# A change to a kernel

A Trainium2 kernel in raw Bass. Each change is traced through the code before it is run; then its result is given, and at the end why.

## The inputs

From the reference program:

~~~python
D_MODEL = 1024
BATCH = 1
SEQ = 512
DEPTH = 1
MLSTM_HEADS = 4
MLSTM_HEAD_DIM = D_MODEL // MLSTM_HEADS
MLSTM_WIDTH = MLSTM_HEADS * MLSTM_HEAD_DIM
MLSTM_CONV = 4
MLSTM_CHUNK = 128
ATTN_GROUPS = ((128, 1), (512, 4), (2048, 16))
ATTN_HEADS_PER_GROUP = 8
ATTN_HEAD_DIM = 64
ATTN_N_GROUPS = len(ATTN_GROUPS)
ATTN_HEADS = ATTN_N_GROUPS * ATTN_HEADS_PER_GROUP
ATTN_WIDTH = ATTN_HEADS * ATTN_HEAD_DIM
ATTN_OUT = ATTN_HEADS_PER_GROUP * ATTN_HEAD_DIM
ATTN_BLOCK = 128
N_BUCKETS = 32
MAX_DISTANCE = 2048
D_FF = -(-8 * D_MODEL // (3 * 256)) * 256
EPS = 1e-6
IN_SIZES = (MLSTM_WIDTH, MLSTM_WIDTH, MLSTM_WIDTH, 2 * MLSTM_HEADS, MLSTM_WIDTH,
            ATTN_WIDTH, ATTN_WIDTH, ATTN_WIDTH, 2 * D_MODEL)
IN_WIDTH = sum(IN_SIZES)
GLA_HEADS = 4
GLA_DK = 128
GLA_DV = 256
GLA_GATE_RANK = 16
GLA_TAU = 16.0
GLA_CHUNK = 64
NSA_HEADS = 8
NSA_GROUPS = 2
NSA_REP = NSA_HEADS // NSA_GROUPS
NSA_DH = 64
NSA_CMP_LEN = 32
NSA_CMP_STRIDE = 16
NSA_SLC_LEN = 64
def setup_inputs(seed=0):
    out = dict(first_inputs(seed))
    for name, value in second_inputs(seed + 1).items():
        if name != "x":
            out[name + "_2"] = value
    return out
def setup_inputs(seed=0):
    import zlib
    import numpy as np
    out = dict(_drawn_inputs(seed))
    spreads = {}
    factors = {'conv_b': 5.586, 'mlstm_norm_g': 4.632, 'nsa_cmp_pe_k_2': 29.98, 'norm_ffn_g': 3.435}
    for name, (base, spread) in spreads.items():
        noise = np.random.default_rng([zlib.crc32(name.encode()), seed]).standard_normal(out[name].shape)
        drawn = base * np.exp(spread * noise) if base else spread * noise
        out[name] = jnp.asarray(drawn.astype(out[name].dtype))
    for name, factor in factors.items():
        out[name] = (out[name] * factor).astype(out[name].dtype)
    return out
~~~

## The kernel

This version passes the check below. Parts that the changes do not touch are left out, as marked.

~~~python
import numpy as np
import concourse.bass as bass
from concourse import mybir
from contextlib import ExitStack
D = 1024
S = 512
DFF = 2816
NR = 3
NW = 3
FFN_PARTS = [(0, 8), (8, 16), (16, 22)]
EPS = 1e-6
NEG = -1e30
# ... lines 13 to 21 left out
_at = 0
for _name, _n in [("ident", 128), ("big", 128), ("mean", 128), ("sel", 512), ("ba", 512), ("bc", 124),
                  ("m01", 124), ("glam", 128), ("unfold", 128), ("strip", 4),
                  ("residue", 4)]:
# ... lines 26 to 31 stand in the diff
        u.append((name, j, k0, k))
    def ffn(sfx):
        for a, b in FFN_PARTS:
            for t in range(a, b):
                add("gate" + sfx, t)
# ... lines 37 to 61 left out
        add("gb", j)
    for j in range(8):
        add("pb", j, 0, 4)
    for j in range(8):
# ... lines 66 to 84 stand in the diff
    for j in range(8):
        add("mn", j)
    for j in range(8):
        add("pn", j, 0, 4)
# ... lines 89 to 99 left out
SB = [2, 3, 4]
OB = 7
NSA_PARTS = [(0, (0, 1)), (3, (0,)), (3, (1,)), (2, (0,)), (2, (1,)), (1, (0, 1))]
def unit_of(name, j=0, k0=0):
    return AT[(name, j, k0)]
class Signal:
    def __init__(self, sem, reached, by=1):
        self.sem, self.reached, self.by, self.n = sem, reached, by, 0
    def next(self, *name):
        self.n += self.by
        self.named(*name)
        return self.sem, self.by
    def named(self, *name):
        assert self.reached.setdefault(name, (self.sem, self.n)) == (self.sem, self.n), name
# ... lines 114 to 116 left out
    def wait_ge(self, sem, value):
        if sem is not None and self.passed.get(id(sem), 0) < value:
            self.passed[id(sem)] = value
            self.eng.wait_ge(sem, value)
# ... lines 121 to 123 left out
class Order:
    def __init__(self):
        self.ring, self.taken, self.turn = [0, 1, 2, 3], 0, 0
        self.holder, self.bank, self.before, self.later = {}, {}, {}, []
        self.turns_apart = False
    def hold(self, bank, *key):
        self.bank[key], self.before[key] = bank, self.holder.get(bank)
        self.holder[bank] = key
# ... lines 132 to 134 left out
    def turn_bank(self, *key):
        self.hold(5 + self.turn % 2, *key)
        self.turn += 1
    def none(self, *a):
        pass
    start = load = split = products = evict = after = fold = spread = none
    ones = gates_1 = gates_2 = bias_vector = store_vectors = gate_columns = none
# ... lines 142 to 149 stand in the diff
class Fill:
    def __init__(self, e, work, points):
        self.e, self.work, self.points = e, list(work), points
        self.total, self.q, self.acc, self.done = 4 * sum(isinstance(x, int) for x in self.work), 0, 0, 0
    def step(self):
        e = self.e
        while self.work:
            it = self.work[0]
            if isinstance(it, int):
                if self.q < 4:
                    quarter(e, it, self.q)
                    if self.q == 3:
# ... lines 162 to 178 stand in the diff
        for _ in range(n):
            self.step()
            self.done += 1
    def __call__(self, w=1):
        self.acc += w * self.total / self.points
        while self.done < int(self.acc + 1e-6):
            self.step()
            self.done += 1
    def drain(self, last=False):
        while self.work:
            self.step()
        if last:
            flush_all(self.e)
def flush(e, turns=True):
    for _ in range(len(e.later)):
        what, i, part = e.later.pop(0)
        if what == "unit":
            name = UNITS[i][0]
            if name in TOKENS and part == 1:
                if not turns:
                    e.later.append((what, i, part))
                    continue
                e.turn_bank("tokens", i)
            e.after(i, part)
            if part < PARTS[name]:
                e.later.append(("unit", i, part + 1))
        elif what == "decay":
            e.decay(i, part)
            if part < 2:
                e.later.append(("decay", i, part + 1))
        elif what == "log_sigmoids":
            e.log_sigmoids_end()
            e.decay(0, 0)
            e.later.append(("decay", 0, 1))
        elif what == "final":
            e.final_norm(i)
            if i < 7:
                e.later.append(("final", i + 1, 1))
def flush_all(e):
    while e.later:
        flush(e)
# ... lines 220 to 235 left out
def unit(e, i):
    nk = UNITS[i][3]
    ahead(e, i)
    e.sum_bank("sum", i)
    if nk == 6:
        e.products(i, range(6))
    else:
        e.products(i, range(nk // 2))
        flush(e)
        e.products(i, range(nk // 2, nk))
    flush(e)
    evict(e, i)
def lead(e, a, norm, last=True):
# ... lines 249 to 288 left out
def mlstm(e):
# ... lines 290 to 304 left out
    e.ring = [0, 1]
    at = 7
    for h in range(4):
        n = 8 if h < 3 else 11
        fill = Fill(e, range(at, at + n), 15)
# ... lines 310 to 329 left out
        fill.drain(h == 3)
# ... lines 331 to 334 left out
def attention_blocks(e):
    items = [(hp, b) for hp in range(4) for b in range(4)]
    at, e.turns_apart = unit_of("qa", 1), True
    for m, (hp, b) in enumerate(items):
        if b == 0:
            n = 9 if hp < 3 else 8
            fill = Fill(e, range(at, at + n), 4 if hp < 3 else 7)
            at += n
        if hp and b == 0:
            fill.quarters(2)
            e.hold(OB, "pv", hp - 1, 3)
            e.attention_out(hp - 1, 3)
        fill(0.5)
        if hp and b == 0:
            e.choose_strips(hp - 1)
# ... lines 350 to 355 stand in the diff
        if hp and b == 0:
            e.hold(4, "unfolded", hp - 1)
            e.unfold(hp - 1)
        if hp and b == 1:
            merge(e, hp - 1)
        if b:
            e.hold(OB, "pv", hp, b - 1)
            e.attention_out(hp, b - 1)
# ... lines 364 to 370 stand in the diff
    e.hold(4, "unfolded", 3)
    e.unfold(3)
    e.hold(OB, "pv", 3, 3)
    e.attention_out(3, 3)
    fill()
    merge(e, 3)
    fill.drain(True)
# ... lines 378 to 384 left out
    e.ring = [0, 1, 2, 3]
# ... lines 386 to 391 left out
    e.ring = [0, 1]
# ... lines 393 to 395 left out
    e.ring = [0, 1, 2, 3]
# ... lines 397 to 401 left out
def ffn(e, sfx, norm):
    e.enter_ffn(sfx)
    at = unit_of("gate" + sfx)
    for a, b in FFN_PARTS:
# ... lines 406 to 409 left out
        for i in range(at, at + n + 8):
            unit(e, i)
        at += n + 8
def gla(e):
    e.enter_gla()
    at = unit_of("small2")
    lead(e, at, "n3")
    for h in range(4):
# ... lines 418 to 467 stand in the diff
    items = [(i, *x) for i in range(4) for x in [(), *NSA_PARTS]]
    fill = Fill(e, range(at, at + 24), len(items) + 1.5)
    def ask(it):
        for hd in (0, 1):
            e.hold(SB[hd], "nqk", it, hd)
# ... lines 473 to 490 left out
    for m, it in enumerate(items):
# ... lines 492 to 509 left out
    fill.drain(True)
    e.split_yn(3)
    e.ring = [0, 1, 2, 3]
# ... lines 513 to 540 left out
def build(nc, xT_d, wst_d, con_d, col_d, relb_d, oh_d, wa2_d, w1_d, w2_d, out_d, scr_d):
# ... lines 542 to 547 left out
    with ExitStack() as ctx:
# ... lines 549 to 561 left out
        PS = ctx.enter_context(nc.psum_tensor("PS", [128, 8, 512], f32))
# ... lines 563 to 568 left out
        def signal(name, by=1):
# ... lines 570 to 572 left out
        def at(*name):
            return reached[name] if counted else reached.get(name, (None, 0))
# ... lines 575 to 581 left out
        pe_done = {n: signal("pe_" + n) for n in ("norm", "mlstm", "attn", "gla", "nsa")}
        act_done = {n: signal("act_" + n) for n in ("norm", "mlstm", "attn", "ffn", "gla", "nsa")}
        dve_done = {n: signal("dve_" + n) for n in ("norm", "mlstm", "attn", "ffn", "gla", "nsa")}
        pool_done = {n: signal("pool_" + n) for n in ("norm", "mlstm", "ffn", "gla")}
# ... lines 586 to 589 left out
        wa2_in, w1_in, w2_in = signal("wa2_in", 16), signal("w1_in", 16), signal("w2_in", 16)
        out_done = [signal(f"out_done{i}", 16) for i in range(2)]
        V = A = T = G = S = Mute()
        def f(ap):
            return ap.bitcast(f32)
        def col(name, j=0, p0=0, p1=128, n=1):
            return COL[p0:p1, COLS[name] + j:COLS[name] + j + n]
# ... lines 597 to 600 left out
        def ident(n=128):
            return con("ident", 0, n, 0, n)
        def part(a, n):
            assert a + n <= 20224
            return AR[:, a:a + n]
        def parts(a, *sizes):
            out = []
            for n in sizes:
                out.append(part(a, n))
                a += n
            return out
        def heads_of(ap, t=4):
            return ap.rearrange("p (t e) -> p t e", t=t)
# ... lines 614 to 633 left out
        ST = [stats[:, 48 * i:48 * i + 48].rearrange("p (x k b i) -> p x k b i", x=3, k=2, b=4) for i in range(2)]
# ... lines 635 to 637 left out
        gb3 = SLOT[0][:, 0:4096].rearrange("p (j t) -> p j t", j=8)
        sgt = SS[0][:, 0:512]
        EB0, EB1, ENB0, ENB1, EKD0, EKD1, NQ0, NQ1, NQ2, NQ3, NKC, NVC, NKS, NKW, NVS, NVW = parts(0, *[512] * 16)
        EB, ENB, EKD, NQ = [EB0, EB1], [ENB0, ENB1], [EKD0, EKD1], [NQ0, NQ1, NQ2, NQ3]
# ... lines 642 to 651 stand in the diff
        kcT, vcs = part(2080, 32), part(2112, 128)
        ZZ, EE = [EB[0]] + NQ[0:3], [ENB[0], NKS, NKW, NVS]
        glam = con("glam").bitcast(i32)
        glam4 = bass.AP(glam.tensor, glam.offset, [list(glam.ap[0]), [0, 4], [1, 128]])
        NPC, Sc, nst = parts(0, 1024, 248, 64)
# ... lines 657 to 721 left out
        class Sync(Order):
            def start(s):
# ... lines 724 to 728 left out
                S.dma_start(C[:, :], con_d).then_inc(*con_in.next("con"))
                S.dma_start(tab[0:32, :], relb_d).then_inc(*table_in.next("tab"))
                S.dma_start(oh[0:33, :], oh_d).then_inc(*table_in.next("oh"))
                s.load(3)
                s.load(4)
            def load(s, i):
                name, j, k0, nk = UNITS[i]
                if i >= NR:
                    sp.wait_ge(*at("lo", i - NR))
                d = S.dma_start(RAW[:, i % NR, 0:nk * 128], wst_d[i, :, 0:nk * 128])
                d.then_inc(*raw_in[i % NR].next("raw", i))
            def store_vectors(s):
                sp.wait_ge(*at("free", "vector", 2))
                d = S.dma_start(scr_d.rearrange("g h i -> h g i"), vecs[0:24, :].rearrange("p (g i) -> p g i", g=3))
                d.then_inc(*vector_out.next("vectors"))
            def enter_attention(s):
                sp.wait_ge(*at("vectors"))
                sp.wait_ge(*at("summed", 3, 3))
            def load_bias(s, hp):
                if hp > 1:
                    sp.wait_ge(*at("free", "qk", hp - 2, 3, 0))
                for i in (0, 1):
                    for g, a, n in ((2, 0, 128), (1, 128, 128), (0, 256, 256)):
                        src = bass.AP(scr_d.tensor, scr_d.offset + (g * 32 + 2 * hp + i) * 384, [[1, 128], [1, n]])
                        d = S.dma_start(BI[hp % 2][:, 512 * i + a:512 * i + a + n], src)
                        d.then_inc(*bias_in[hp % 2].next("bias", hp, i, g))
            def attention_softmax(s, hp, b):
                if b == 3 and hp < 2:
                    s.load_bias(hp + 2)
            def enter_gla(s):
# ... lines 759 to 769 stand in the diff
                    S.dma_start(out_d[:, j, :], XT[:, j, :]).then_inc(*out_done[0].next("out", j))
            def finish(s):
                sp.wait_ge(*at("out", 6))
                sp.wait_ge(*at("out", 7))
        class Tensor(Order):
            def free(s, *key):
                if s.before[key]:
                    pe.wait_ge(*at("free", *s.before[key]))
            def products(s, i, ks):
# ... lines 779 to 781 left out
                for k in ks:
# ... lines 783 to 790 left out
                    if k == nk - 1:
                        m.then_inc(*unit_sum.next("unit", i))
            def fold(s, norm):
# ... lines 794 to 802 left out
                t.then_inc(*pe_done["norm"].next("folded", norm))
# ... lines 804 to 918 left out
            def attention_out(s, hp, b):
# ... lines 920 to 924 left out
                blocks = [(0, 0, b - 1, b > 0, False), (0, 128, b, b == 0, True), (1, 256, b, True, False),
# ... lines 926 to 931 left out
                t.then_inc(*pe_done["attn"].next("pv", hp, b))
            def unfold(s, hp):
# ... lines 934 to 936 left out
                t.then_inc(*pe_done["attn"].next("unfolded", hp))
            def shares(s, hp):
                pe.wait_ge(*at("share", hp))
                for x in (0, 1):
# ... lines 941 to 947 left out
                    t.then_inc(*pe_done["attn"].next("shared", hp, x))
            def log_sigmoids(s):
                pe.wait_ge(*at("wa2"))
                pe.wait_ge(*at("alpha"))
                for h in range(4):
# ... lines 953 to 955 left out
                    t.then_inc(*pe_done["gla"].next("ls_sum", h))
            def gla_scores(s, h):
                b = s.bank["attn", h]
                s.free("attn", h)
                pe.wait_ge(*at("free", "sum", unit_of("gq", h)))
                pe.wait_ge(*at("free", "sum", unit_of("gk", h)))
                for t_ in range(4):
                    o = t_ * 128
# ... lines 964 to 1010 stand in the diff
                t.then_inc(*pe_done["gla"].next("hidden"))
            def compress_out(s):
                b = s.bank["compressed",]
                s.free("compressed")
                pe.wait_ge(*at("w2"))
                pe.wait_ge(*at("free", "compress"))
                for g in (0, 1):
                    T.matmul(PS[64 * g:64 * g + 64, b, 0:31], w2s[0:64, 0:64], hid[0:64, 31 * g:31 * g + 31], start=True,
                             stop=True)
                for g in (0, 1):
                    t = T.matmul(PS[0:31, b, 128 + 64 * g:192 + 64 * g], hid[64:128, 31 * g:31 * g + 31],
                                 w2s[64:128, 192:256], start=True, stop=True)
                t.then_inc(*pe_done["gla"].next("compressed"))
            def nsa_scores(s, it):
                i, n, branches = it
                W = 128 * (n + 1)
                pe.wait_ge(*at("free", "sum", unit_of("kw")))
# ... lines 1028 to 1034 left out
                t.then_inc(*pe_done["nsa"].next("scored", it))
            def few_scores(s, it):
                pe.wait_ge(*at("free", "sum", unit_of("kw")))
                pe.wait_ge(*at("free", "compressed"))
# ... lines 1039 to 1045 left out
                t.then_inc(*pe_done["nsa"].next("scored", it))
            def nsa_turn(s, it, hd):
# ... lines 1048 to 1053 left out
                t.then_inc(*pe_done["nsa"].next("p_turned", it, hd))
# ... lines 1055 to 1084 left out
        class Scalar(Order):
# ... lines 1086 to 1203 left out
            def split_ya(s, h):
                for j in (0, 1):
                    act.wait_ge(*at("free", "hm", h, j))
                    t = A.activation(AH[:, 2 * h + j, :], ya[j], ACT.Copy, scale=1.0)
                    t.then_inc(*act_done["mlstm"].next("ya", "hi", 2 * h + j))
            def attention_softmax(s, hp, b):
                act.wait_ge(*at("max", hp, b))
                for i in (0, 1):
                    for x, a in ((0, score_column(b)), (2, 256)):
                        P = SS[b % 2][:, 512 * i + a:512 * i + (512 if x else 256)]
                        t = A.activation(P, P, ACT.Exp, bias=ST[hp % 2][:, x, 0, b, i:i + 1],
                                         accum_out=ST[hp % 2][:, x, 1, b, i:i + 1])
                t.then_inc(*act_done["attn"].next("p", hp, b))
            def attention_turn(s, hp, b, i):
                if i:
# ... lines 1219 to 1221 left out
                    t.then_inc(*act_done["attn"].next("free", "turn", hp, b, i))
            def attention_out(s, hp, b):
# ... lines 1224 to 1226 left out
                t.then_inc(*act_done["attn"].next("free", "pv", hp, b))
            def unfold(s, hp):
                act.wait_ge(*at("below", hp))
                A.activation(e_x, e_x, ACT.Exp).then_inc(*act_done["attn"].next("weight", hp))
            def split_yb(s, hp):
                act.wait_ge(*at("yb", hp))
                t = A.activation(AH[:, hp, :], yb, ACT.Copy, scale=1.0)
                t.then_inc(*act_done["attn"].next("yb", "hi", hp))
            def log_sigmoids(s):
                for h in range(4):
                    act.wait_ge(*at("ls_abs", h))
                    A.activation(EE[h], EE[h], ACT.Exp, scale=-1.0).then_inc(*act_done["gla"].next("ls_exp", h))
                for h in range(4):
                    act.wait_ge(*at("ls_exp", h))
                    t = A.activation(EE[h], EE[h], ACT.Ln, bias=col("one"))
                    t.then_inc(*act_done["gla"].next("ls_ln", h))
            def decay(s, h, p):
                z, e, w = EB[h % 2], ENB[h % 2], EKD[h % 2]
                if p == 0:
                    act.wait_ge(*at("scan", h))
                    A.activation(z, w, ACT.Exp, scale=1.0 / 16).then_inc(*act_done["gla"].next("decay_q", h))
                    A.activation(e, w, ACT.Exp, scale=-1.0 / 16).then_inc(*act_done["gla"].next("decay_k", h))
# ... lines 1249 to 1259 stand in the diff
                    t = A.activation(HH[:, 2 * h + j, :], yf[j], ACT.Copy, scale=1.0)
                    t.then_inc(*act_done["gla"].next("yg", "hi", 2 * h + j))
            def compress(s):
                act.wait_ge(*at("hidden"))
                t = A.activation(th3[:, 0:62], PS[:, s.bank["compress",], 0:62], ACT.Tanh, scale=0.5)
                t.then_inc(*act_done["gla"].next("hidden_tanh"))
            def nsa_softmax(s, it):
# ... lines 1267 to 1269 left out
                for hd in (0, 1):
# ... lines 1271 to 1273 left out
                    t.then_inc(*act_done["nsa"].next("p", it, hd))
            def few_softmax(s, it):
                act.wait_ge(*at("below", it))
                A.activation(Sc, Sc, ACT.Exp).then_inc(*act_done["nsa"].next("p", it))
            def nsa_turn(s, it, hd):
                n = len(it[2]) * (it[1] + 1) * 128
                if hd == 0:
                    act.wait_ge(*at("p_turned", it, hd))
                    t = A.activation(NPT[:, 0:n], PS[:, s.bank["nturn", it, hd], 0:n], ACT.Copy, scale=1.0)
                    t.then_inc(*act_done["nsa"].next("free", "nturn", it, hd))
            def few_turn(s, it, hd):
# ... lines 1285 to 1287 left out
                t.then_inc(*act_done["nsa"].next("free", "nturn", it, hd))
            def keep_yn(s, i):
                act.wait_ge(*at("pv", i))
                t = A.activation(NQ[i], PS[:, s.bank["npv", i], :], ACT.Copy, scale=1.0)
                t.then_inc(*act_done["nsa"].next("free", "npv", i))
            def split_yn(s, j):
                act.wait_ge(*at("free", "npv", j))
                act.wait_ge(*at("unit", unit_of("pg", 7)))
                t = A.activation(HH[:, j, :], NQ[j], ACT.Copy, scale=1.0)
                t.then_inc(*act_done["nsa"].next("yn", "hi", j))
# ... lines 1298 to 1306 left out
        class Vector(Order):
# ... lines 1308 to 1364 left out
            def evict(s, i):
# ... lines 1366 to 1385 left out
                elif name in ("pa", "pg"):
                    gate = unit_of({"pa": "ga", "pg": "mg"}[name], j)
# ... lines 1388 to 1391 left out
                elif name in ("pb", "pn"):
                    gate, M = (unit_of("gb", j), MG3) if name == "pb" else (unit_of("mn", j), NM3)
# ... lines 1394 to 1400 left out
                elif name == "out":
                    dve.wait_ge(*at("unit", i))
# ... lines 1403 to 1406 left out
                elif name in ("up", "up2"):
                    x, XH, XL = ("f", HH, HL) if name == "up" else ("f2", AH, AL)
                    a, p = j // 8 * 8, ffn_tile(name, j, 2)
                    dve.wait_ge(*at("unit", i))
# ... lines 1411 to 1413 left out
                elif name == "down":
                    last = unit_of("down", j, k0 - 8) if k0 else unit_of("out", j)
                    dve.wait_ge(*at("unit", i))
                    dve.wait_ge(*at("free", "sum", last))
# ... lines 1418 to 1421 left out
                elif name == "down2":
                    dve.wait_ge(*at("unit", i))
# ... lines 1424 to 1432 left out
                elif name == "gv":
                    s.scaled(i, vtm).then_inc(*bank_read.next(*free))
                elif name == "gq":
                    dve.wait_ge(*at("unit", i))
                    dve.wait_ge(*at("eb", j))
                    t = V.scalar_tensor_tensor(out=qe[j % 2], in0=src, scalar=float(128 ** -0.5), in1=EB[j % 2],
                                               op0=ALU.mult, op1=ALU.mult)
                    t.then_inc(*bank_read.next(*free))
                elif name == "gk":
# ... lines 1442 to 1448 stand in the diff
                elif name == "gr":
                    s.scaled(i, rr[:, j % 2 * 512:j % 2 * 512 + 512]).then_inc(*bank_read.next(*free))
                elif name == "nq":
                    s.scaled(i, NQ[j], scale=0.125).then_inc(*bank_read.next(*free))
                elif name in ("kc", "vc", "ks", "kw"):
                    dst = {"kc": NKC, "vc": NVC, "ks": NKS, "kw": NKW}[name]
                    s.scaled(i, dst).then_inc(*bank_read.next(*free))
                elif name in ("vs", "vw"):
                    s.scaled(i, vtm).then_inc(*bank_read.next(*free))
# ... lines 1458 to 1476 left out
            def after(s, i, p):
# ... lines 1478 to 1487 left out
                elif name in ("om", "ga", "gb", "mg", "mn"):
                    x = gate_tile(i)
                    dve.wait_ge(*at("tanh", i))
                    V.tensor_scalar(x, x, 0.5, 0.5, ALU.mult, ALU.add).then_inc(*dve_done["attn"].next("gate", i))
# ... lines 1492 to 1494 left out
                elif name == "gr":
# ... lines 1496 to 1498 left out
                    t.then_inc(*dve_done["gla"].next("gate", i))
# ... lines 1500 to 1504 left out
                    s.kept(i, name, j)
            def kept(s, i, name, j):
                if name == "va":
                    s.slot_free(j % 4)
# ... lines 1509 to 1517 stand in the diff
            def ones(s):
                for v in hv:
                    t = V.memset(heads_of(v)[:, :, 256:257], 1.0)
                t.then_inc(*dve_done["mlstm"].next("ones"))
                V.memset(tab[32:33, :], NEG).then_inc(*dve_done["mlstm"].next("neg"))
            def gates_1(s):
# ... lines 1524 to 1526 left out
                V.tensor_scalar(r0, r0, col("bif", 0, 0, 4), None, ALU.add, ALU.bypass).then_inc(
                    *dve_done["mlstm"].next("gate_i2"))
                dve.wait_ge(*at("free", "sum", 2))
                V.tensor_scalar(r1, r1, col("bif", 1, 0, 4), None, ALU.add, ALU.bypass).then_inc(
# ... lines 1531 to 1651 left out
                V.tensor_tensor(norm_x, t_x[:, 0:8], t_x[:, 8:16], ALU.add).then_inc(*dve_done["attn"].next("whole", hp))
# ... lines 1653 to 1669 left out
                V.tensor_tensor(yb, yb, OT[:, 0, :], ALU.add).then_inc(*dve_done["attn"].next("yb", hp))
                s.rest_of("yb", AH, AL, hp, yb)
            def enter_gla(s):
                V.memset(reset, 1.0).then_inc(*dve_done["gla"].next("reset_1"))
                dve.wait_ge(*at("reset_1"))
                V.memset(reset.rearrange("p (n c) -> p n c", c=64)[:, :, 0:1], 0.0).then_inc(
                    *dve_done["gla"].next("reset"))
            def log_sigmoids(s):
                for h in range(4):
                    dve.wait_ge(*at("ls_sum", h))
                    t = V.tensor_scalar(ZZ[h], PS[:, s.bank["ls", h], :], col("balpha", h), None, ALU.add, ALU.bypass)
                    t.then_inc(*dve_done["gla"].next("free", "ls", h))
                    dve.wait_ge(*at("free", "ls", h))
                    t = V.scalar_tensor_tensor(out=EE[h], in0=ZZ[h], scalar=-1.0, in1=ZZ[h], op0=ALU.mult, op1=ALU.max)
                    t.then_inc(*dve_done["gla"].next("ls_abs", h))
            def log_sigmoids_end(s):
                V.memset(attn, 0.0).then_inc(*dve_done["gla"].next("attn_zero"))
                for h in range(4):
                    dve.wait_ge(*at("ls_ln", h))
                    t = V.scalar_tensor_tensor(out=ZZ[h], in0=ZZ[h], scalar=0.0, in1=EE[h], op0=ALU.min, op1=ALU.subtract)
                    t.then_inc(*dve_done["gla"].next("ls", h))
            def decay(s, h, p):
                z, e, w = EB[h % 2], ENB[h % 2], EKD[h % 2]
                w3 = w.rearrange("p (n c) -> p n c", c=64)
                if p == 0:
                    dve.wait_ge(*at("ls", h))
                    dve.wait_ge(*at("reset"))
                    V.tensor_tensor_scan(w, reset, ZZ[h], 0.0, ALU.mult, ALU.add).then_inc(
                        *dve_done["gla"].next("scan", h))
                elif p == 1:
                    dve.wait_ge(*at("decay_k", h))
                    V.tensor_copy(dec[:, 8 * h:8 * h + 8], z.rearrange("p (n c) -> p n c", c=64)[:, :, 63:64]).then_inc(
                        *dve_done["gla"].next("dec", h))
                    V.tensor_tensor(w3, w3[:, :, 63:64].to_broadcast([128, 8, 64]), w3, ALU.subtract).then_inc(
                        *dve_done["gla"].next("rest", h))
                    dve.wait_ge(*at("free", "spread", "n3"))
                    dve.wait_ge(*at("dec", h))
                    V.tensor_tensor(z, z, RB, ALU.mult).then_inc(*dve_done["gla"].next("eb", h))
                    V.tensor_tensor(e, e, RB, ALU.mult).then_inc(*dve_done["gla"].next("enb", h))
                else:
                    dve.wait_ge(*at("decay_kd", h))
                    V.tensor_tensor(w, w, RB, ALU.mult).then_inc(*dve_done["gla"].next("ekd", h))
            def final_norm(s, j):
                dve.wait_ge(*at("free", "spread", "n4"))
                V.scalar_tensor_tensor(out=XT[:, j, :], in0=XT[:, j, :], scalar=col("final_g", j), in1=R1, op0=ALU.mult,
                                       op1=ALU.mult).then_inc(*dve_done["gla"].next("x", "final", j))
            def gla_scores(s, h):
                dve.wait_ge(*at("scored", h))
# ... lines 1718 to 1749 stand in the diff
                    s.rest_of("yg", HH, HL, 2 * h + j, yf[j])
            def compress_blocks(s, c):
                src, pe_ = ((NKC, "pek"), (NVC, "pev"))[c]
                dve.wait_ge(*at("free", "sum", unit_of(("kc", "vc")[c])))
                for x in (0, 1):
                    pex = col(pe_, 0, 64 * x, 64 * x + 64, 16)
                    peb = bass.AP(pex.tensor, pex.offset, [list(pex.ap[0]), [1, 16], [0, 31]])
                    for g in (0, 1):
                        own = src[64 * g:64 * g + 64, :]
                        win = bass.AP(own.tensor, own.offset + x, [list(own.ap[0]), [2, 16], [16, 31]])
                        dst = BLK[c][64 * x:64 * x + 64, :].rearrange("p (m g n) -> p m g n", m=16, g=2)[:, :, g, :]
                        t = V.tensor_tensor(dst, win, peb, ALU.add)
                t.then_inc(*dve_done["gla"].next("blocks", c))
            def compress(s):
                x, h = th3[:, 0:62], hid[:, 0:62]
                dve.wait_ge(*at("hidden_tanh"))
                V.tensor_scalar(x, x, 0.5, 0.5, ALU.mult, ALU.add).then_inc(*dve_done["gla"].next("hidden_sig"))
                dve.wait_ge(*at("hidden_sig"))
                V.tensor_tensor(h, x, PS[:, s.bank["compress",], 0:62], ALU.mult).then_inc(
                    *dve_done["gla"].next("free", "compress"))
            def compress_out(s):
                b = s.bank["compressed",]
                dve.wait_ge(*at("compressed"))
                V.tensor_copy(kcT[:, 0:31], PS[:, b, 0:31])
                V.tensor_copy(vcs[0:31, :], PS[0:31, b, 128:256]).then_inc(*dve_done["gla"].next("free", "compressed"))
# ... lines 1775 to 1862 left out
        class Pool(Order):
# ... lines 1864 to 1869 left out
            def add_up(s, norm, n):
# ... lines 1871 to 1877 left out
                t.then_inc(*pool_done["norm"].next("acc", norm, n))
# ... lines 1879 to 1886 left out
            def fold(s, norm):
                pool.wait_ge(*at("free", "fold", norm))
                t = G.tensor_tensor(RC[:, 0:4], RC[:, 0:4], col("nhalf", 0, n=4), ALU.pow)
                t.then_inc(*pool_done["norm"].next("root", norm))
            def two_folds(s):
# ... lines 1892 to 1894 left out
                t.then_inc(*pool_done["norm"].next("root", "n4"))
# ... lines 1896 to 1898 left out
            def evict(s, i):
# ... lines 1900 to 1902 left out
                elif name in ("gate", "gate2"):
# ... lines 1904 to 1906 left out
                    t.then_inc(*pool_done["ffn"].next("silu2", i))
# ... lines 1908 to 1912 left out
            def rms(s, dst, src, scale, done, *name):
                G.tensor_scalar(dst, src, scale, EPS, ALU.mult, ALU.add).then_inc(*done.next(*name, "mean"))
                pool.wait_ge(*at(*name, "mean"))
                G.tensor_tensor(dst, dst, col("nhalf", 0, n=dst.shape[1]), ALU.pow).then_inc(*done.next(*name))
            def numerators(s, h, t_):
                if t_ == 2:
                    pool.wait_ge(*at("aggr", h, 2))
                    s.rms(rs_m[:, 0:3], var[:, 0:3], 1.0, pool_done["mlstm"], "rs_m", h, 0)
# ... lines 1921 to 1929 stand in the diff
                    G.tensor_tensor(XT[:, j, :], XT[:, j, :], TMP[name][j % 2], ALU.add).then_inc(
                        *pool_done["norm"].next("x", name, j))
        sp = pe = act = dve = pool = Waits(Mute())
# ... lines 1933 to 1937 left out
        V, A, T, G, S = nc.vector, nc.scalar, nc.tensor, nc.gpsimd, nc.sync
        sp, act, pool, dve, pe = Waits(S), Waits(A), Waits(G), Waits(V), Waits(T)
# ... lines 1940 to 2047 left out
def kernel(**inputs):
# ... lines 2049 to 2067 left out
    w1 = np.stack([inputs[k][0].reshape(16, 2, 64, 64) for k in ("nsa_cmp_w1_k_2", "nsa_cmp_w1_v_2")])
# ... lines 2069 to 2079 left out
~~~

## The check

Each version is built for the chip and then run in the instruction-level simulator with its race detector on. The run must end, and the outputs must be finite and agree with the reference within bounds. A version can fail by a data race, a semaphore race, a deadlock, NaN or inf, wrong values, a read of memory that it has not written, or a refusal by the build. The simulator fills memory that was never written with NaN and refuses most reads of bytes that still belong to an earlier tile.

## Change 1, to the kernel above

~~~diff
--- before.py
+++ after.py
@@ -26,6 +26,12 @@
     CON[_name] = _at
     _at += _n
 NCON = _at
+GLA_FIRST = [("gv", 0), ("gv", 1), ("gr", 0), ("gr", 1), ("gq", 0), ("gk", 0), ("gv", 2)]
+GLA_UNITS = [([("gv", 3), ("gq", 1)], [("gk", 1), ("gv", 4)]),
+             ([("gv", 5), ("gq", 2), ("gr", 2)], [("gr", 3), ("gk", 2), ("gv", 6)]),
+             ([("gv", 7), ("gq", 3), ("gr", 4)], [("gr", 5), ("gk", 3), ("kc", 0)]),
+             ([("vc", 0), ("gr", 6), ("gr", 7)], [("nq", 0), ("nq", 1)],
+              [("nq", 2), ("nq", 3), ("ks", 0), ("kw", 0), ("vs", 0), ("vw", 0)])]
 def unit_order():
     u = []
     def add(name, j, k0=0, k=8):
@@ -66,19 +72,8 @@
         add("out", j)
     ffn("")
     add("small2", 0)
-    for h in range(4):
-        g = [("gv", 2 * h), ("gv", 2 * h + 1), ("gq", h), ("gk", h)]
-        if h == 0:
-            g[2:2] = [("gr", 0), ("gr", 1)]
-        if h > 1:
-            g[0:0] = [("gr", 2 * h - 2), ("gr", 2 * h - 1)]
-        for n, j in g:
-            add(n, j)
-    add("gr", 6)
-    add("gr", 7)
-    for n in ("kc", "vc", "nq", "ks", "kw", "vs", "vw"):
-        for i in range(4 if n == "nq" else 1):
-            add(n, i)
+    for n, j in GLA_FIRST + [x for h in range(4) for w in GLA_UNITS[h] for x in w]:
+        add(n, j)
     for j in range(8):
         add("mg", j)
         add("pg", j)
@@ -142,8 +137,8 @@
     spread_max = scores = numerators = last_norm = gated = split_ya = none
     enter_attention = load_bias = attention_scores = attention_softmax = attention_turn = attention_out = none
     choose_strips = unfold = shares = split_yb = enter_ffn = two_folds = two_spreads = fold_part = enter_gla = log_sigmoids = log_sigmoids_end = none
-    decay = final_norm = gla_scores = gla_update = gla_out = gla_state = gla_scale = gla_square = gla_gated = none
-    split_yg = compress_blocks = compress = compress_out = none
+    decay = final_norm = gla_scores = gla_updates = gla_states = gla_outs = gla_gated = none
+    split_yg = compress_load = compress_blocks = compress = compress_out = none
     enter_nsa = nsa_scores = nsa_softmax = nsa_scale = nsa_turn = nsa_out = none
     few_scores = few_softmax = few_scale = few_turn = few_out = keep_yn = split_yn = none
     post_factor = post_norm = post_next = post_add = finish = none
@@ -162,17 +157,9 @@
                         evict(e, it)
                     self.q += 1
                     return
-            elif it[0] == "compress":
-                e.turn_bank("compress")
-                e.compress()
             elif it[0] == "decay":
                 e.decay(it[1], 0)
                 e.later.append(("decay", it[1], 1))
-            elif it[0] == "blocks":
-                e.compress_blocks(it[1])
-            elif it[0] == "compressed":
-                e.turn_bank("compressed")
-                e.compress_out()
             self.work.pop(0)
             self.q = 0
     def quarters(self, n):
@@ -350,6 +337,7 @@
         fill(0.5)
         if hp < 3 and b == 3:
             fill.drain()
+        flush(e, b < 3)
         if m + 1 < len(items):
             ask(e, *items[m + 1])
             e.attention_softmax(*items[m + 1])
@@ -364,7 +352,6 @@
         for i in (0, 1):
             e.turn_bank("turn", hp, b, i)
             e.attention_turn(hp, b, i)
-        flush(e)
     fill(0.5)
     e.choose_strips(3)
     fill(0.5)
@@ -418,50 +405,53 @@
         e.sum_bank("ls", h)
     e.log_sigmoids()
     e.later.append(("log_sigmoids", 0, 1))
-    for i in range(at + 3, at + 7):
-        unit(e, i)
-    flush_all(e)
+    for n, j in GLA_FIRST[2:]:
+        unit(e, unit_of(n, j))
     e.later.append(("final", 0, 1))
-    at += 7
+    e.ring = [0, 1]
     for h in range(4):
-        e.ring = [0, 1]
+        gla_turned(e, h)
         if h < 3:
-            n = 6 if h else 4
-            r = 2 if h else 0
-            work = [*range(at, at + r), ("decay", h + 1), *range(at + r, at + n)]
-        else:
-            n = 2
-            work = [at, at + 1, unit_of("kc"), unit_of("vc"), ("blocks", 0), ("blocks", 1), unit_of("nq", 0),
-                    unit_of("nq", 1), ("compress",), unit_of("nq", 2), unit_of("nq", 3), ("compressed",)]
-            work += [unit_of(n_) for n_ in ("ks", "kw", "vs", "vw")]
-        at += n
-        fill = Fill(e, work, 20)
-        e.hold(SB[0], "attn", h)
+            e.decay(h + 1, 0)
+            e.later.append(("decay", h + 1, 1))
+        units(e, GLA_UNITS[h][0])
+        for x in (0, 1):
+            e.hold(SB[x], "o", h, x)
+        e.gla_outs(h)
+        if h == 3:
+            e.compress_load()
+            e.compress_blocks(0)
+            e.compress_blocks(1)
+        units(e, GLA_UNITS[h][1])
+    gla_turned(e, 4)
+    last = GLA_UNITS[3][2]
+    units(e, last[:2])
+    e.turn_bank("compress")
+    e.compress()
+    units(e, last[2:4])
+    e.turn_bank("compressed")
+    e.compress_out()
+    units(e, last[4:])
+def units(e, names):
+    Fill(e, [unit_of(n, j) for n, j in names], 1).drain()
+def gla_turned(e, h):
+    if h < 4:
+        e.turn_bank("attn", h)
         e.gla_scores(h)
-        fill(2)
-        for t in range(4):
-            for n in (2 * t, 2 * t + 1):
-                if n < 7:
-                    e.hold(SB[1 + n % 2], "update", h, n)
-                    e.gla_update(h, n)
-            fill()
-            if t:
-                e.gla_scale(h, t - 1)
-            e.hold((OB, SB[0])[t % 2], "o", h, t)
-            e.gla_out(h, t)
-            for n in (2 * t, 2 * t + 1):
-                e.gla_state(h, n)
-                fill()
-            e.gla_square(h, t)
-        e.gla_scale(h, 3)
-        fill(3)
-        for j in range(2):
-            e.turn_bank("on", h, j)
-        e.gla_gated(h)
-        fill()
-        e.split_yg(h)
-        fill()
-        fill.drain(h == 3)
+    if h:
+        e.turn_bank("on", h - 1, 0)
+        e.gla_gated(h - 1, 0)
+    if h < 4:
+        for x in range(4):
+            e.hold((*SB, OB)[x], "update", h, x)
+        e.gla_updates(h)
+    if h:
+        e.turn_bank("on", h - 1, 1)
+        e.gla_gated(h - 1, 1)
+    if h < 4:
+        e.gla_states(h)
+    if h:
+        e.split_yg(h - 1)
 def nsa(e):
     e.enter_nsa()
     at = unit_of("mg")
@@ -642,10 +632,12 @@
         BLK = [part(0, 992), part(1024, 992)]
         W1 = [part(6144, 1024), part(7168, 1024)]
         nsa_at = 8192
-        (qe0, qe1, ke0, ke1, kdt0, kdt1, gv0, gv1, kd, vtm, rr, St0, St1, on, gst, yf_g, th2, wa2, alr, dec, reset, hid,
-         th3, w2s) = parts(nsa_at, 512, 512, 512, 512, 512, 512, 1024, 1024, 512, 512, 1024, 256, 256, 1024, 32, 512,
+        (qe0, qe1, ke0, ke1, kdt0, kdt1, gv0, gv1, kd, vtm, rr, on, gst, yf_g, th2, wa2, alr, dec, reset, hid,
+         th3, w2s) = parts(nsa_at, 512, 512, 512, 512, 512, 512, 1024, 1024, 512, 512, 1024, 1024, 32, 512,
                            512, 512, 512, 32, 512, 64, 64, 256)
-        qe, ke, kdt, gv, St = [qe0, qe1], [ke0, ke1], [kdt0, kdt1], [gv0, gv1], [St0, St1]
+        qe, ke, kdt, gv = [qe0, qe1], [ke0, ke1], [kdt0, kdt1], [gv0, gv1]
+        St = [part(6144 + 256 * n, 256) for n in range(7)]
+        UPDATE = [(0, 0), (1, 0), (0, 256), (1, 256), (2, 0), (3, 0), (2, 256)]
         attn = alr
         gts = kd
         yf = [yf_g, wa2]
@@ -759,11 +751,10 @@
                 sp.wait_ge(*at("free", "sum", unit_of("gate", 0)))
                 S.dma_start(wa2[0:16, :], wa2_d).then_inc(*wa2_in.next("wa2"))
                 S.dma_start(w2s, w2_d).then_inc(*w2_in.next("w2"))
-            def gla_gated(s, h):
-                if h == 0:
-                    sp.wait_ge(*at("ls", 3))
-                    for c in (0, 1):
-                        S.dma_start(W1[c], w1_d[c]).then_inc(*w1_in.next("w1", c))
+            def compress_load(s):
+                sp.wait_ge(*at("across", 3, 1))
+                for c in (0, 1):
+                    S.dma_start(W1[c], w1_d[c]).then_inc(*w1_in.next("w1", c))
             def post_next(s, name, j):
                 if name == "fpost2" and j % 2 == 0:
                     sp.wait_ge(*at("x", name, j))
@@ -964,47 +955,47 @@
                     t = T.matmul(PS[:, b, o:o + 128], ke[h % 2][:, o:o + 128], qe[h % 2][:, o:o + 128], start=True,
                                  stop=True)
                 t.then_inc(*pe_done["gla"].next("scored", h))
-            def gla_update(s, h, n):
-                b, pb, t_ = s.bank["update", h, n], 64 * (n % 2), n // 2
-                s.free("update", h, n)
+            def gla_updates(s, h):
                 pe.wait_ge(*at("free", "tokens", unit_of("gk", h)))
                 pe.wait_ge(*at("free", "tokens", unit_of("gv", 2 * h)))
                 pe.wait_ge(*at("free", "tokens", unit_of("gv", 2 * h + 1)))
-                t = T.matmul(PS[:, b, 0:256], kdt[h % 2][pb:pb + 64, t_ * 128:(t_ + 1) * 128],
-                             heads_of(gv[h % 2])[pb:pb + 64, t_, :], start=True, stop=True)
-                t.then_inc(*pe_done["gla"].next("update", h, n))
-            def gla_out(s, h, t_):
-                b = s.bank["o", h, t_]
-                s.free("o", h, t_)
+                for x in range(4):
+                    s.free("update", h, x)
+                for n in range(7):
+                    x, c = UPDATE[n]
+                    pb, t_ = 64 * (n % 2), n // 2
+                    t = T.matmul(PS[:, s.bank["update", h, x], c:c + 256], kdt[h % 2][pb:pb + 64, t_ * 128:(t_ + 1) * 128],
+                                 heads_of(gv[h % 2])[pb:pb + 64, t_, :], start=True, stop=True)
+                    t.then_inc(*pe_done["gla"].next("update", h, n))
+            def gla_outs(s, h):
                 pe.wait_ge(*at("free", "attn", h))
-                for p0, p1, whole in ((0, 128, False),) if t_ else ((0, 64, True), (64, 128, False)):
-                    t = T.matmul(PS[p0:p1, b, 0:256], attn[:, t_ * 128 + p0:t_ * 128 + p1], heads_of(gv[h % 2])[:, t_, :],
-                                 start=True, stop=whole)
-                t.then_inc(*pe_done["gla"].next("inside", h, t_))
-            def gla_state(s, h, n):
-                if n == 0:
-                    return
-                b, pb = s.bank["o", h, n // 2], 64 * (n % 2)
-                pe.wait_ge(*at("free", "update", h, n - 1))
-                t = T.matmul(PS[pb:pb + 64, b, 0:256], qe[h % 2][:, n * 64:n * 64 + 64], St[(n - 1) % 2], start=False,
-                             stop=True)
-                t.then_inc(*pe_done["gla"].next("across", h, n))
-            def gla_gated(s, h):
-                pe.wait_ge(*at("free", "o", h, 3))
-                for j in (0, 1):
-                    b = s.bank["on", h, j]
-                    s.free("on", h, j)
-                    for q in range(4):
-                        t = T.transpose(PS[:, b, q * 128:(q + 1) * 128],
-                                        on[:, q * 256 + j * 128:q * 256 + j * 128 + 128], ident())
-                    t.then_inc(*pe_done["gla"].next("on_turned", h, j))
+                for x in (0, 1):
+                    s.free("o", h, x)
+                for t_ in range(4):
+                    T.matmul(PS[:, s.bank["o", h, t_ // 2], t_ % 2 * 256:t_ % 2 * 256 + 256],
+                             attn[:, t_ * 128:(t_ + 1) * 128], heads_of(gv[h % 2])[:, t_, :], start=t_ % 2 == 0, stop=False)
+                pe.wait_ge(*at("state", h, 6))
+                for n in range(1, 8):
+                    t_, pb = n // 2, 64 * (n % 2)
+                    t = T.matmul(PS[pb:pb + 64, s.bank["o", h, t_ // 2], t_ % 2 * 256:t_ % 2 * 256 + 256],
+                                 qe[h % 2][:, n * 64:n * 64 + 64], St[n - 1], start=False, stop=n in (2, 3, 6, 7))
+                    if n in (3, 7):
+                        t.then_inc(*pe_done["gla"].next("across", h, n // 4))
+            def gla_gated(s, h, j):
+                b = s.bank["on", h, j]
+                pe.wait_ge(*at("free", "o", h, 1))
+                s.free("on", h, j)
+                for q in range(4):
+                    t = T.transpose(PS[:, b, q * 128:(q + 1) * 128], on[:, q * 256 + j * 128:q * 256 + j * 128 + 128],
+                                    ident())
+                t.then_inc(*pe_done["gla"].next("on_turned", h, j))
             def compress(s):
                 b = s.bank["compress",]
                 s.free("compress")
                 for m in range(16):
                     for c in (0, 1):
                         if m == 0:
-                            pe.wait_ge(*at("w1", c))
+                            pe.wait_ge(*at("w1", 1))
                             pe.wait_ge(*at("blocks", c))
                         t = T.matmul(PS[64 * c:64 * c + 64, b, 0:62], W1[c][:, 64 * m:64 * m + 64],
                                      BLK[c][:, 62 * m:62 * m + 62], start=m == 0, stop=m == 15)
@@ -1249,11 +1240,13 @@
                 elif p == 1:
                     act.wait_ge(*at("rest", h))
                     A.activation(w, w, ACT.Exp, scale=1.0 / 16).then_inc(*act_done["gla"].next("decay_kd", h))
-            def gla_square(s, h, t_):
-                act.wait_ge(*at("across", h, 2 * t_ + 1))
-                t = A.activation(on[:, t_ * 256:(t_ + 1) * 256], PS[:, s.bank["o", h, t_], 0:256], ACT.Square,
-                                 accum_out=gst[:, t_:t_ + 1])
-                t.then_inc(*act_done["gla"].next("squared", h, t_))
+            def gla_outs(s, h):
+                for t_ in range(4):
+                    act.wait_ge(*at("across", h, t_ // 2))
+                    t = A.activation(on[:, t_ * 256:(t_ + 1) * 256],
+                                     PS[:, s.bank["o", h, t_ // 2], t_ % 2 * 256:t_ % 2 * 256 + 256], ACT.Square,
+                                     accum_out=gst[:, t_:t_ + 1])
+                t.then_inc(*act_done["gla"].next("squared", h))
             def split_yg(s, h):
                 for j in (0, 1):
                     act.wait_ge(*at("free", "on", h, j))
@@ -1442,7 +1435,7 @@
                     dve.wait_ge(*at("unit", i))
                     dve.wait_ge(*at("enb", j))
                     if j > 1:
-                        dve.wait_ge(*at("across", j - 2, 7))
+                        dve.wait_ge(*at("across", j - 2, 1))
                     V.tensor_tensor(ke[j % 2], src, ENB[j % 2], ALU.mult)
                     dve.wait_ge(*at("ekd", j))
                     V.tensor_tensor(kd, src, EKD[j % 2], ALU.mult).then_inc(*bank_read.next(*free))
@@ -1509,9 +1502,9 @@
                 elif name == "vm" and j > 3:
                     dve.wait_ge(*at("summed", j // 2 - 2, 3))
                 elif name == "gv" and j > 3:
-                    dve.wait_ge(*at("across", j // 2 - 2, 7))
+                    dve.wait_ge(*at("across", j // 2 - 2, 1))
                 elif name == "gk" and j > 1:
-                    dve.wait_ge(*at("across", j - 2, 7))
+                    dve.wait_ge(*at("across", j - 2, 1))
                 dve.wait_ge(*at("turned", i))
                 t = V.tensor_copy(unit_tokens(i)[1], heads_of(PS[:, s.bank["tokens", i], :]))
                 t.then_inc(*dve_done["mlstm"].next("free", "tokens", i))
@@ -1718,32 +1711,35 @@
                 dve.wait_ge(*at("attn_zero"))
                 V.copy_predicated(heads_of(attn), glam4, heads_of(PS[:, s.bank["attn", h], :])).then_inc(
                     *dve_done["gla"].next("free", "attn", h))
-            def gla_state(s, h, n):
-                if n == 7:
-                    return
-                src = PS[:, s.bank["update", h, n], 0:256]
-                dve.wait_ge(*at("update", h, n))
-                if n == 0:
-                    t = V.tensor_copy(St[0], src)
-                else:
-                    if n > 1:
-                        dve.wait_ge(*at("across", h, n - 1))
-                    dve.wait_ge(*at("dec", h))
-                    dve.wait_ge(*at("free", "update", h, n - 1))
-                    t = V.scalar_tensor_tensor(out=St[n % 2], in0=St[(n - 1) % 2], scalar=dec[:, 8 * h + n:8 * h + n + 1],
-                                               in1=src, op0=ALU.mult, op1=ALU.add)
-                t.then_inc(*dve_done["gla"].next("free", "update", h, n))
-            def gla_scale(s, h, t_):
-                dve.wait_ge(*at("rs_g", h, t_))
-                V.tensor_scalar(on[:, t_ * 256:(t_ + 1) * 256], PS[:, s.bank["o", h, t_], 0:256], gst[:, 8 + t_:9 + t_],
-                                0.5, ALU.mult, ALU.mult).then_inc(*dve_done["gla"].next("free", "o", h, t_))
-            def gla_gated(s, h):
-                for j in (0, 1):
-                    dve.wait_ge(*at("on_turned", h, j))
-                    dve.wait_ge(*at("gate", unit_of("gr", 2 * h + j)))
-                    t = V.scalar_tensor_tensor(out=yf[j], in0=PS[:, s.bank["on", h, j], :], scalar=col("glag", j),
-                                               in1=rr[:, j * 512:(j + 1) * 512], op0=ALU.mult, op1=ALU.mult)
-                    t.then_inc(*dve_done["gla"].next("free", "on", h, j))
+            def gla_states(s, h):
+                dve.wait_ge(*at("dec", h))
+                for n in range(7):
+                    x, c = UPDATE[n]
+                    src = PS[:, s.bank["update", h, x], c:c + 256]
+                    dve.wait_ge(*at("update", h, n if n in (5, 6) else 2 + n % 2 if n < 4 else 6))
+                    if n == 0:
+                        t = V.tensor_copy(St[0], src)
+                    else:
+                        dve.wait_ge(*at("state", h, n - 1))
+                        t = V.scalar_tensor_tensor(out=St[n], in0=St[n - 1], scalar=dec[:, 8 * h + n:8 * h + n + 1],
+                                                   in1=src, op0=ALU.mult, op1=ALU.add)
+                    t.then_inc(*dve_done["gla"].next("state", h, n))
+                    if n in (2, 3, 5, 6):
+                        dve_done["gla"].named("free", "update", h, x)
+            def gla_outs(s, h):
+                dve.wait_ge(*at("rs_g", h))
+                for t_ in range(4):
+                    t = V.tensor_scalar(on[:, t_ * 256:(t_ + 1) * 256],
+                                        PS[:, s.bank["o", h, t_ // 2], t_ % 2 * 256:t_ % 2 * 256 + 256],
+                                        gst[:, 8 + t_:9 + t_], 0.5, ALU.mult, ALU.mult)
+                    if t_ % 2:
+                        t.then_inc(*dve_done["gla"].next("free", "o", h, t_ // 2))
+            def gla_gated(s, h, j):
+                dve.wait_ge(*at("on_turned", h, j))
+                dve.wait_ge(*at("gate", unit_of("gr", 2 * h + j)))
+                t = V.scalar_tensor_tensor(out=yf[j], in0=PS[:, s.bank["on", h, j], :], scalar=col("glag", j),
+                                           in1=rr[:, j * 512:(j + 1) * 512], op0=ALU.mult, op1=ALU.mult)
+                t.then_inc(*dve_done["gla"].next("free", "on", h, j))
             def split_yg(s, h):
                 for j in (0, 1):
                     dve.wait_ge(*at("free", "on", h, j))
@@ -1921,9 +1917,9 @@
             def last_norm(s, h):
                 pool.wait_ge(*at("aggr", h, 3))
                 s.rms(rs_m[:, 3:4], var[:, 3:4], 1.0, pool_done["mlstm"], "rs_m", h, 1)
-            def gla_square(s, h, t_):
-                pool.wait_ge(*at("squared", h, t_))
-                s.rms(gst[:, 8 + t_:9 + t_], gst[:, t_:t_ + 1], 1.0 / 256, pool_done["gla"], "rs_g", h, t_)
+            def gla_outs(s, h):
+                pool.wait_ge(*at("squared", h))
+                s.rms(gst[:, 8:12], gst[:, 0:4], 1.0 / 256, pool_done["gla"], "rs_g", h)
             def post_add(s, name, j):
                 if j not in ON_DVE[name]:
                     pool.wait_ge(*at("post", name, j))
~~~

### Trace

1. Hunks in order.
   - Unit tables `GLA_FIRST`, `GLA_UNITS` and `unit_order`.
   - `Order` stub names.
   - `Fill` loses its compress and blocks items.
   - The attention `flush` moves and becomes `flush(e, b < 3)`.
   - The `gla` driver is rewritten (banks 2, 3, 4, 7, turn banks 5 and 6, ring [0, 1]).
   - `St` becomes seven tiles at 6144, and the parts behind it shift by 512.
   - The W1 load moves.
   - PE, ACT, DVE and Pool bodies are rewritten for updates, states, outs and gating.
   - `across` indices change from 7 to 1.

2. Unit order. GLA_FIRST holds gv0, gv1, gr0, gr1, gq0, gk0, gv2. The heads then give gv3 gq1 | gk1 gv4 | gv5 gq2 gr2 | gr3 gk2 gv6 | gv7 gq3 gr4 | gr5 gk3 kc | vc gr6 gr7 | nq0 nq1 | nq2 nq3 ks kw vs vw. Each of gv0-7, gr0-7, gq0-3 and gk0-3 occurs once, and `gla` issues the same sequence. Lookups go by `unit_of`, so order and prefetch agree.

3. Is decay ready at the first head? `later` holds log_sigmoids. Unit gr0 flushes twice: the first emits decay(0,0), the second decay(0,1). Unit gr1 emits decay(0,2). The gq0 and gk0 evictions follow, so `eb` 0 and `ekd` 0 are signalled earlier in DVE order. For head 1, `e.decay(1, 0)` precedes gv3, gq1 and gk1. One flush per unit is enough for `eb` before gq1 and `ekd` before gk1. The body of `quarter` is left out.

4. The removed `flush_all` before head 0: are the gk0 tokens emitted before `gla_updates(0)` waits for them? gk0 evicts, then unit gv2 (nk 8) flushes twice, which emits up to two parts of gk0. Heads 1, 2 and 3 have gv4, gv6 and kc behind their gk. That covers the wait.

5. Update banks. UPDATE puts n=0,2 in bank 2, n=1,3 in bank 3, n=4,6 in bank 4 and n=5 in bank 7. Even n read rows 0-63 and odd n rows 64-127, so no bank gets two row tiles. Each matmul has `start=True`. By the Trainium skill's PSUM page that clears bits and not data, and nothing accumulates here, so n=0 survives n=2. The DVE waits are update 2, 3, 2, 3, 6, 5, 6 for n=0..6. Each is the last write of its bank, so no read meets a PE write in it. The frees are named at n=2 (x 0), 3 (x 1), 5 (x 3) and 6 (x 2), each the last read of its bank.

6. Output banks. `o` takes banks 2 and 3 after `free update h 0/1`. t_=0 starts bank 2 and clears all its bits; t_=1 has `start=False` on clear bits in disjoint columns and overwrites. The same holds for t_=2,3 in bank 3. The state matmuls n=1..7 then add on set bits at partitions 0 or 64. n=0 has no previous state, correctly. t_=0 and t_=2 never get `stop`, which has no effect on hardware as that page states. `across h 0` fires at n=3, after bank 2's last write, and `across h 1` at n=7. ACT waits `t_ // 2`, so it reads bank 2 while PE writes bank 3.

7. Seven states. St covers 6144..7936. NKS, NKW and NVS begin at 6144, 6656 and 7168, and they serve as EE[1..3]. Does a write hit a live EE? ACT's writes were awaited through `ls_ln`; the `ls` operations read EE on DVE before any `gla_states`, and DVE waits for `update`, which PE issues behind `free tokens` of gk0, a DVE increment later than those reads. For head h+1, DVE waits an update that PE issues after across(h), so the old St is read out. Inside a head every n waits `state h n-1`. PE waits `state h 6` before reading any St.

8. W1 shares 6144..8192. Can the DMA overtake St readers? `compress_load` waits `across 3 1`, the last PE read, and that follows `state 3 6`. SP is asked after `gla_outs(3)`, and the loads needed for it precede in SP order. `compress` waits `at("w1", 1)`, both DMAs' 32 counts, so a partial sum of two DMAs cannot satisfy it. The later ks eviction waits its unit, which PE issues after the W1 reads.

9. BLK covers 0..992 and 1024..2016, over EB and ENB. The last readers, gq3 and gk3, are on DVE in an earlier unit group. kc and vc are evicted before `compress_blocks`, whose waits name them. NKC and NVC at 5120 and 5632 stay below St.

10. Buffer reuse. qe[0] for gq2 waits its unit, behind across(0) on PE. gv4 and gk2 tokens wait `across 0 1`, emitted in `gla_outs(0)` before them. rr: gr2 evicts after `gla_gated(0, ...)` in turned(1), gr4 after gated(1), gr6 after gated(2), and by then DVE has waited for those reads' `free on` signals, which its `split_yg` asks for. `on`: ACT squares wait across(h), behind PE's transposes of h-1. attn: `copy_predicated` waits `scored`, behind PE's outs of h-1. yf is read by `rest_of` on DVE, which follows the ACT copy; its next write waits `on_turned`, which PE signals behind `free o h 1`, a DVE increment later than that read.

11. Turn banks. attn h, on h-1 0, on h-1 1 alternate 5/6. The second `on` waits `free attn h`, whose DVE operation is emitted first. No circular wait. Pool's rms takes [128,4] with `nhalf` n=4, and gst 8:12 reaches DVE through `rs_g h`.

12. The end of `gla` no longer drains `later`. The vw token stage is still pending as `nsa` starts. Would an NSA write take vtm, or an NSA output wait for tokens not yet emitted? Fill over mg0 flushes early, and the first item uses only compressed data. `enter_nsa` and the tile addresses are left out, so this stays a risk without a shown fault.

13. The attention flush. At b=3 tokens are deferred. The next iteration flushes with b=0, and `attention_out(hp, 0)` comes only at b=1. The last leftovers go at `fill.drain(True)`. `slot_free` is left out; its wait at the earlier place cannot be checked.

14. The shift by 512 moves wa2 to 17440 and w2s to 19136, with the DMA gated on `free sum gate 0`. SP issues it late in the FFN. The FFN's use of those columns is left out. The `gla` layout in the arena shrinks, so no space problem arises.

15. The riskiest new access is St over EE and W1, closed by the `ls_ln` chain, the `update` waits and `sp.wait_ge(*at("across", 3, 1))`. No printed line yields a fault. The pending vw stage and the moved DMA targets hold the remaining doubt. The forecast is that the version passes.

Verdict before the run: it passes the check (chance of passing: 73 in 100).

### Result

The version passed the check. It also gave the right result on a Trainium2 chip.

## Why change 1 passed

A near version failed with a semaphore race:

~~~text
SemaphoreRace: PE (I-12846) waits for semaphore $142 w1_in >= 16, which can be met by SP (I-509) (incremented it to 16) and also by SP (I-510) (incremented it to 32): on hardware the wait may pass after either.
~~~

From that version to this one:

~~~diff
--- before.py
+++ after.py
@@ -996,5 +996,5 @@
                     for c in (0, 1):
                         if m == 0:
-                            pe.wait_ge(*at("w1", c))
+                            pe.wait_ge(*at("w1", 1))
                             pe.wait_ge(*at("blocks", c))
                         t = T.matmul(PS[64 * c:64 * c + 64, b, 0:62], W1[c][:, 64 * m:64 * m + 64],
~~~

The easiest place to break was the W1 load. Both DMAs increment the one signal `w1_in`: `S.dma_start(W1[c], w1_d[c]).then_inc(*w1_in.next("w1", c))`, reaching 16 and then 32. In the near version PE waited with `at("w1", c)`, so its wait for c = 0 was for 16. The message says that SP (I-509) or SP (I-510) can meet it.

The Trainium skill's DMA page states why: engine completions of two DMAs in flight on one semaphore mix, so 16 can be reached before the first load has landed. Here `pe.wait_ge(*at("w1", 1))` asks for 32, the total of the two printed increments, which nothing less than both full loads can give. That rule comes from the message and that page.

The kernel before the change also waited with `at("w1", c)`. It issued the loads at head 0's gating, long before `compress` in head 3. In between, SP issued further weight loads on the same queue, and before `compress` PE waited for `lo` signals that come behind those loads; distance in time by itself would not have ordered the wait. `compress_load` now issues them after the last state read, close to `compress`.

The late load is itself needed: `St` covers 6144 to 7936, inside W1's 6144 to 8192, and `sp.wait_ge(*at("across", 3, 1))` follows the last PE read of `St`.

The trace in hindsight. The forecast was right. Step 8 decided it: the 32 count, and the wait on `across 3 1`.

Step 7 is false in "Inside a head every n waits `state h n-1`": n = 0 is a plain `tensor_copy` with no state wait, so six of the seven do. Its reuse of `St[0]` is covered by the update wait, which step 7 gives.

Steps 3 and 4 rest on the left-out body of `quarter` and on the left-out `PARTS`; step 10's yf claim rests on the left-out `rest_of`. Steps 12, 13 and 14 say which lines are left out. The result settles their doubts for this version: the pending vw stage, the moved flush and the shifted DMA targets caused no failure in the check, and the chip result was right.

To carry over. When a change moves two DMA loads that share one semaphore closer to their reader, check that the reader waits for the sum of both increments, not the first one's count, unless the second load's increment is ordered after that wait or after the first load's increment, or the reader has already waited for a signal that shows both loads complete.
